# A change to a kernel

A Trainium2 kernel in raw Bass. Each change is traced through the code before it is run; then its result is given, and at the end why.

## The inputs

From the reference program:

~~~python
D_MODEL = 1024
BATCH = 1
SEQ = 256
DEPTH = 2
CTX_LEN = 256
GRID_W = 64
EPS = 1e-6
SSM_WIDTH = 512
SSM_GROUP = 16
SSM_GROUPS = SSM_WIDTH // SSM_GROUP
SSM_STATE = 64
DT_MIN = 0.001
DT_MAX = 0.1
RET_WIDTH = 512
RET_HEADS = 4
RET_HEAD_DIM = RET_WIDTH // RET_HEADS
RET_CHUNK = 128
ROPE_BASE = 10000.0
PEER_HEADS = 8
PEER_NKEYS = 128
PEER_EXPERTS = PEER_NKEYS * PEER_NKEYS
PEER_DKEY = 128
PEER_TOPK = 16
PEER_BLOCK = 128
IN_COLS = SSM_WIDTH + 4 * RET_WIDTH + 2 * D_MODEL
IN_SPLITS = (SSM_WIDTH, SSM_WIDTH + RET_WIDTH, SSM_WIDTH + 2 * RET_WIDTH,
             SSM_WIDTH + 3 * RET_WIDTH, SSM_WIDTH + 4 * RET_WIDTH,
             SSM_WIDTH + 4 * RET_WIDTH + D_MODEL)
kernel_name = "hybrid_s5_retention_peer_diffusion_trunk"
~~~

The reference program's inputs, by name, type and shape:

~~~text
x: float32 [1, 256, 1024]
c: float32 [1, 1024]
ctx: float32 [1, 256, 1024]
c_ctx: float32 [1024]
w_mod: float32 [2, 1024, 6144]
b_mod: float32 [2, 6144]
norm1_g: float32 [2, 1024]
norm2_g: float32 [2, 1024]
w_in: float32 [2, 1024, 4608]
ssm_B_re: float32 [2, 32, 64, 16]
ssm_B_im: float32 [2, 32, 64, 16]
ssm_C_re: float32 [2, 32, 16, 64]
ssm_C_im: float32 [2, 32, 16, 64]
ssm_D: float32 [2, 512]
ssm_lam_re_f: float32 [2, 32, 64]
ssm_lam_im_f: float32 [2, 32, 64]
ssm_log_dt_f: float32 [2, 32]
ssm_lam_re_b: float32 [2, 32, 64]
ssm_lam_im_b: float32 [2, 32, 64]
ssm_log_dt_b: float32 [2, 32]
w_ssm_glu: float32 [2, 512, 2048]
ret_decay_f: float32 [2, 4]
ret_decay_b: float32 [2, 4]
w_ret_up: float32 [2, 512, 1024]
w_out: float32 [2, 1024, 1024]
peer_w_q: float32 [2, 1024, 1024]
peer_sub_keys: float32 [2, 8, 2, 128, 64]
peer_u: float32 [2, 16384, 1024]
peer_v: float32 [2, 16384, 1024]
final_norm_g: float32 [1024]
~~~

## The kernel

This version passes the check below. Parts that the changes do not touch are left out, as marked.

~~~python
import math
from contextlib import ExitStack
import concourse.bass as bass
import numpy as np
from concourse import mybir
P = 128
DM = 1024
KD = DM // P
CTX, SEQ = 256, 256
TL = CTX + SEQ
DEPTH = 2
SSM = 512
# ... lines 13 to 21 left out
RING = 4
# ... lines 23 to 26 left out
S5_ITER = 4
# ... lines 28 to 38 left out
C_POW, C_DIAG = 660, 677
C_PAIR = 693
C_N = 757
# ... lines 42 to 44 left out
N_BMOD, N_G, N_FG, N_LAM, N_DEC, N_D, N_C = 0, 96, 128, 136, 328, 344, 360
N_N = 376
# ... lines 47 to 53 left out
LANES = DEPTH * NG
B_FRE, B_FIM, B_BRE, B_BIM, B_RE, B_IM, B_CRE, B_CIM = range(8)
STAGES = [("mod", 0, 0)]
for _l in range(DEPTH):
    STAGES += [("norm1", _l, 0), ("front", _l, 0), ("s5", _l, 0), ("ret", _l, 0), ("merge", _l, 0)]
    for _h in ((1, 0) if _l < DEPTH - 1 else (1,)):
# ... lines 60 to 72 left out
def dense_tokens(l):
    return 384 if l < DEPTH - 1 else 192
def gathers(l):
    return NK if l < DEPTH - 1 else NK // 2
# ... lines 77 to 82 left out
def units_of(stage):
    return {"mod": EARLY, "front": FRONT_UNITS + LATE * (stage[1] == 0), "s5": 4 * S5_ITER, "ret": DIST_UNIT,
# ... lines 85 to 109 left out
def spills_before(st):
    return sum(dense_tokens(s[1]) // 8 for s in STAGES[:STAGES.index(st)] if s[0] == "gates" and s[1] < DEPTH - 1)
def next_route(st):
    return ("norm2", 0, 0) if st == ("route", 0, 1) else None
def routes_by(l):
    return 2 if l < DEPTH - 1 else 3
# ... lines 116 to 119 left out
        self.eng, self.sem, self.n, self.extra = eng, sem, 0, None
# ... lines 121 to 133 left out
def build_program(nc, a, until=None):
    stages = STAGES if until is None else STAGES[:until]
    ctx = ExitStack()
    with ctx:
        def sb(name, shape, dt=F32, on=ctx):
            return on.enter_context(nc.sbuf_tensor(name, shape, dt))
        def sem(name):
            return ctx.enter_context(nc.semaphore(name))
        lend = ExitStack()
        xT = sb("xT", [P, KD, TL], on=lend)
        lend.close()
        lend = ExitStack()
        hLo0 = sb("hLo0", [P, KD, TL], F32R, on=lend)
        lend.close()
        lend = ExitStack()
        hot = sb("hot", [P, 4, 2, 4, P], on=lend)
        lend.close()
        ehi = sb("ehi", [P, 4, DM], F32R)
        cst = sb("cst", [P, C_N])
        par = sb("par", [P, N_N])
        s5p = sb("s5p", [P, 6, LANES])
        lg = sb("lg", [P, DEPTH * 2 * RH])
        modT = sb("modT", [P, DEPTH, 6, KD, 2])
        gain = sb("gain", [P, DEPTH, 2, KD, 2])
        lend = ExitStack()
        ring = sb("ring", [P, RING, SLOT], on=lend)
        lend.close()
# ... lines 161 to 167 stand in the diff
        lend.close()
        lend = ExitStack()
        hHi = sb("hHi", [P, KD, TL], F32R, on=lend)
        lend.close()
        ugH = sb("ugH", [P, 2 * CT, TL], F32R, on=mix)
        lend = ExitStack()
        uT = sb("uT", [P, CT, TL], on=lend)
        lend.close()
        uL = sb("uL", [P, CT, TL], F32R, on=mix)
        vN = sb("vN", [P, TL // P, SSM], on=mix)
        kT = sb("kT", [P, RH, TL], on=mix)
        lend = ExitStack()
        pj = sb("pj", [P, 24, TL], on=lend)
        lend.close()
        lend = ExitStack()
        hiP = sb("hiP", [P, KD, TL], F32R, on=lend)
        loP = sb("loP", [P, KD, TL], F32R, on=lend)
        lend.close()
        lend = ExitStack()
        sb("w_space", [P, 16, TL], on=lend)
        wX = sb("wX", [P, 2, SLOT], F32R, on=lend)
        lend.close()
        lend = ExitStack()
        sb("q_space", [P, RH, TL], on=lend)
        gL = sb("gL", [P, RH, TL], F32R, on=lend)
        lend.close()
        sb("pj_space", [P, 24, TL], on=mix)
        qT, gT, gsT, grT = pj[:, 0:4, :], pj[:, 4:8, :], pj[:, 8:16, :], pj[:, 16:24, :]
        sub = ExitStack()
# ... lines 197 to 199 left out
        sub.close()
        sub = ExitStack()
# ... lines 202 to 204 left out
        sub.close()
        sub = ExitStack()
# ... lines 207 to 213 left out
        lend = ExitStack()
        hs1 = sb("hs1", [P, KD, TL], on=lend)
        lend.close()
        lend = ExitStack()
        hLo1 = sb("hLo1", [P, KD, TL], F32R, on=lend)
        lend.close()
        wk = sb("wk", [P, 2, 8, P], on=sub)
        kbar = sb("kbar", [P, 2, 240], on=sub)
        mk = sb("mk", [P, 8, P], on=sub)
        late = ExitStack()
        mrowL = sb("mrowL", [P, 3 * DM], on=late)
        late.close()
# ... lines 226 to 232 left out
        sub.close()
        sub = ExitStack()
# ... lines 235 to 241 left out
        sub.close()
        sub = ExitStack()
        mL = sb("mL", [P, KD, TL], F32R, on=sub)
        sub.close()
        sub = ExitStack()
# ... lines 247 to 251 left out
        sub.close()
        mix.close()
        peer = ExitStack()
        first = ExitStack()
        h2a = sb("h2a", [P, KD, 2, 384], F32R, on=first)
        idxA = sb("idxA", [P, 3, 384], on=first)
        first.close()
        first = ExitStack()
# ... lines 260 to 264 left out
        first.close()
# ... lines 266 to 269 left out
        over = ExitStack()
        spill = sb("spill", [P, 2, NK - NEAR, 8], on=over)
        over.close()
        over = ExitStack()
# ... lines 274 to 280 left out
        last_ = ExitStack()
        gateA = sb("gateA", [P, 384 // 8, NEAR, 8], on=last_)
        last_.close()
        gateB = sb("gateB", [P, NK, 192], on=over)
        zeros = sb("zeros", [P, P], on=over)
        over.close()
        over = ExitStack()
# ... lines 288 to 311 left out
        over.close()
        over = ExitStack()
        yout = sb("yout", [P, 3, DM], on=over)
        sq3 = sb("sq3", [P, KD, 256], on=over)
        over.close()
        over = ExitStack()
        fout = sb("fout", [P, KD, 256], on=over)
        over.close()
        peer.close()
        ps = ctx.enter_context(nc.psum_tensor("ps", [P, 8, 512], F32))
# ... lines 322 to 328 left out
        stored = sem("stored")
        used = [sem(f"used{s}") for s in range(RING)]
        dve_own, act_own = sem("dve_own"), sem("act_own")
        cond_zero, cond_ready, mod_row, mod_col, mod_done = sem("cond_zero"), sem("cond_ready"), sem("mod_row"), sem("mod_col"), sem("mod_done")
        mod_out = sem("mod_out")
# ... lines 334 to 341 stand in the diff
        sq_ready, mean_ready, std_ready, h_ready = sem("sq_ready"), sem("mean_ready"), sem("std_ready"), sem("h_ready")
        h_scaled = sem("h_scaled")
        proj_out = sem("proj_out")
        phase_ready, table_ready = sem("phase_ready"), sem("table_ready")
        nth_ready = sem("nth_ready")
# ... lines 347 to 375 left out
        ident = cst[:, C_ID:C_ID + P]
        hL = pj[:, 0:KD, 0:CTX]
        iota = cst[:, C_IOTA:C_IOTA + P]
        eps = cst[:, C_EPS:C_EPS + 1]
# ... lines 380 to 386 left out
        def unit_used(eng, u, i=None, per=0):
            n = u // RING + 1
            eng.wait_ge(used[u % RING], n if i is None else i * (per // RING) + n)
# ... lines 390 to 408 left out
        def layer_width(l):
            return (0, TL) if l < DEPTH - 1 else (CTX, TL)
        def peer_tiles(l):
            if l < DEPTH - 1:
# ... lines 413 to 419 left out
        def _(sp):
            sp.dma_start(cst[:, :], a["consts"]).then_inc(const_in, 16)
            sp.dma_start(par[:, :], a["params"]).then_inc(const_in, 16)
            sp.dma_start(xT[:, :, :], a["x_t"]).then_inc(const_in, 16)
            def load(u, src, i=None, per=0):
                n = u // RING
                if i is None:
                    if n >= 1:
                        sp.wait_ge(used[u % RING], n)
                else:
                    sp.wait_ge(used[u % RING], i * (per // RING) + n)
                w = src.shape[-1]
                sp.dma_start(ring[:, u % RING, 0:w], src).then_inc(unit_in[u % RING], 16)
            def stream(u, src, count):
# ... lines 434 to 437 left out
                with sp.Fori(0, turns_) as i:
                    for k in range(RING):
                        load(u + head + k, src[bass.ds(i * RING + (head + k), 1)].rearrange("o p n -> (o p) n"), i, RING)
            def load_in(l, k, i=None):
                e, n = BASE[("experts", l, 0)] + k, units_before(("experts", l, 0)) + k - RING
                if i is not None:
                    sp.wait_ge(a_ready, i * RING + (n + 1))
                    src = a["experts"][l, bass.ds(i * RING + k, 1)].rearrange("o p n -> (o p) n")
                else:
                    if k >= RING:
                        sp.wait_ge(a_ready, n + 1)
                    else:
                        sp.wait_ge(used[e % RING], e // RING)
                    src = a["experts"][l, k]
                sp.dma_start(ring[:, e % RING, 0:DM], src[:, 0:DM]).then_inc(u_in[e % RING], 16)
            def load_out(l, k, i=None):
                e = BASE[("experts", l, 0)] + k
                sp.wait_ge(used[e % RING], e // RING if i is None else i + e // RING)
                src = a["experts"][l, k] if i is None else a["experts"][l, bass.ds(i * RING + k, 1)].rearrange("o p n -> (o p) n")
                sp.dma_start(ring[:, e % RING, DM:2 * DM], src[:, DM:2 * DM]).then_inc(unit_in[e % RING], 16)
# ... lines 458 to 462 left out
            def experts_turns(l, first, n):
                with sp.Fori(0, n) as i:
# ... lines 465 to 472 left out
            for st in stages:
# ... lines 474 to 477 left out
                elif kind == "front":
# ... lines 479 to 481 left out
                            for m in (2 * k, 2 * k + 1):
                                load(u + late_at(m), a["w_mod"][0, EARLY + m])
                    sp.wait_ge(h_ready, KD * (norms_before(("norm1", l, 0)) + 1))
                    sp.dma_start(mcst[:, :], a["mixer_consts"]).then_inc(mcst_in, 16)
# ... lines 486 to 492 stand in the diff
                        for b in range(T8):
                            src = scratch.rearrange("(j r) g x -> r g j x", j=4)[0:16, :, :, 16 * b:16 * b + P]
                            dst = mk[16 * b:16 * b + 16, :, :].rearrange("p (g j) x -> p g j x", g=2)
                            sp.dma_start(dst, src).then_inc(m_in, 16)
# ... lines 497 to 501 left out
                    for i in range(1, S5_ITER):
                        load(u + 4 * i + 1, a["w_side"][l, 3 * i])
                        load(u + 4 * i + 2, a["w_side"][l, 3 * i + 1])
                        if i + 1 < S5_ITER:
# ... lines 506 to 513 left out
                elif kind == "route":
                    stream(u, a["w_q"][l], WQ_UNITS)
                    if h == 1:
                        sp.wait_ge(h_ready, KD * (norms_before(("norm2", l, h)) + 1))
                        sp.dma_start(keys[:, :, :], a["keys"][l]).then_inc(keys_in, 16)
# ... lines 519 to 523 left out
                elif kind == "gates" and l < DEPTH - 1:
                    gb = groups_before(st)
                    experts_begin(l)
                    with sp.Fori(0, dense_tokens(l) // 16) as i:
                        for b in range(2):
                            count(sp, gate_ready, i * 4 + (gb + 2 * b + 2))
                            sp.dma_start(a["gate_scratch"][bass.ds(i * 2 + b, 1)].rearrange("o p n t -> (o p) n t"),
                                         spill[:, b, :, :]).then_inc(spill_out[b], 16)
                elif kind == "experts" and l < DEPTH - 1:
                    back = a["gate_scratch"].rearrange("m p n t -> p m n t")
                    load_in(l, RING)
                    for b in range(NEAR // BACK):
                        experts_turns(l, RING + BACK * b, BACK // RING)
                        s_ = slice(BACK * b, BACK * (b + 1))
                        for parity in range(2):
                            sp.wait_ge(spill_out[parity], 8 * spills_before(st))
                        count(sp, w_ready, units_before(st) + BACK * (b + 1))
                        sp.dma_start(gateA[:, :, s_, :], back[:, :, s_, :]).then_inc(gate_back, 16)
# ... lines 542 to 548 left out
                elif kind == "final":
                    sp.wait_ge(fin_ready, KD)
                    sp.dma_start(a["out"], fout[:, :, :]).then_inc(stored, 16)
                    sp.wait_ge(stored, 16)
        @block.gpsimd
        def _(pool):
# ... lines 555 to 558 left out
            for st in stages:
# ... lines 560 to 570 left out
                elif kind == "gates":
# ... lines 572 to 574 left out
                    if l == DEPTH - 1:
# ... lines 576 to 598 left out
                elif kind == "front" and l:
                    pool.wait_ge(nat_low, l + 1)
                    pool.wait_ge(proj_out, 18 * l + 3)
                    pool.tensor_tensor(hL, hHi[:, :, CTX:TL].bitcast(F32), hLo1[:, :, CTX:TL].bitcast(F32),
                                       ALU.add).then_inc(h_rebuilt, 1)
# ... lines 604 to 607 left out
        def _(pe):
            pe.wait_ge(const_in, 48)
            def mm(out, w, x, start, stop, **k):
                return pe.matmul(out, w, x, start=start, stop=stop, **k)
            def norm_mean(st, sqb, w):
                n = norms_before(st)
                for k in range(KD):
                    pe.wait_ge(sq_ready, KD * n + k + 1)
                    last = mm(ps[:, mean_bank(st), 0:w], cst[:, C_ONES_D:C_ONES_D + P], sqb[:, k, :], k == 0, k == KD - 1)
                last.then_inc(mean_ready, 1)
            def mod_row_of(v, n, bank, cond, i=0):
# ... lines 619 to 625 left out
                last.then_inc(used[v % RING], 1)
# ... lines 627 to 630 left out
            def mod_columns(l, s0, s1, row, bank, begin=0):
                count(pe, mod_row, l * MOD_UNITS + MOD_UNITS // 6 * s1)
                for c in range(s0 * KD, s1 * KD):
                    at = (c - begin * KD) * P
                    last = mm(ps[:, bank, 2 * c:2 * c + 2], row[:, at:at + P], cst[:, C_SEL:C_SEL + 2], True, True)
                last.then_inc(mod_col, 1)
            for st in stages:
                kind, l, h = st
                u = BASE[st]
                if kind == "mod":
                    norm_mean(("norm1", 0, 0), hT, TL)
                    pe.wait_ge(cond_ready, 1)
                    mod_rows(u, 0, 0, EARLY, 0, cond0)
# ... lines 644 to 651 left out
                elif kind == "front":
                    for k in range(FRONT_UNITS):
# ... lines 654 to 698 left out
                        last.then_inc(used[f % RING], 1)
                        if l == 0:
                            if k == 1:
                                pe.wait_ge(proj_out, 1)
                            for m in (2 * k, 2 * k + 1):
                                mod_row_of(u + late_at(m), EARLY + m, 4 + m % 4, cond0)
                    if l == 0:
                        mod_columns(0, 2, 5, mrowL, 6, 2)
                elif kind == "s5":
# ... lines 708 to 710 left out
                    def chunks(i):
                        n = 4 * l + i
                        pe.wait_ge(ys_ready, max(n - 1, 0))
                        for g in range(8):
                            for h_ in range(2):
                                rows = unat[:, 8 * i + g, :, :].rearrange("p r c -> p (r c)")
                                last = mm(ps[HALF * (1 - h_):HALF * (1 - h_) + HALF, 7, NC * g:NC * g + NC], rows,
                                          ident[:, h_::2], True, True)
                        last.then_inc(u2_ps, 1)
                    def weights(i, c):
# ... lines 721 to 723 left out
                            pe.wait_ge(s_taken, n)
                        pe.wait_ge(w_copied, 2 * n + c)
                        for g in range(8):
                            last = pe.transpose(ps[:, 4 + g // 4, (g % 4) * P:(g % 4) * P + P], qk[:, c, g, :], ident)
                        last.then_inc(w_ps, 1)
# ... lines 729 to 734 stand in the diff
                                for c in range(2):
                                    for j in range(4):
                                        g = 4 * g2 + j
# ... lines 738 to 745 stand in the diff
                        pe.wait_ge(u2_copied, n + 1)
                        for c in range(2):
                            for g in range(8):
                                for d in range(2):
# ... lines 750 to 752 left out
                    def read(i):
                        n = 4 * l + i
                        pe.wait_ge(m_in, 128 * (n + 1))
# ... lines 756 to 763 left out
                    def columns(i):
                        n = 4 * l + i
                        pe.wait_ge(yn_ready, n + 1)
                        if i + 1 < S5_ITER:
# ... lines 768 to 770 left out
                        for t in range(T8):
                            for h_ in range(2):
                                last = mm(ps[HALF * h_:HALF * h_ + HALF, 7, NC * t:NC * t + NC], ynat[:, t, :],
                                          ident[:, NC * h_:NC * h_ + NC], True, True)
                        last.then_inc(yt_ps, 1)
                    def side(k, i):
# ... lines 777 to 796 left out
                        last.then_inc(used[v % RING], 1)
                    def rotated():
                        pe.wait_ge(s_taken, 4 * (l + 1))
                        pe.wait_ge(proj_out, 18 * l + FRONT_UNITS + 2)
                        for j, src in enumerate((qT, kT)):
                            if j:
                                pe.wait_ge(ys_ready, 4 * (l + 1))
                            for hd in range(RH):
                                last = mm(ps[:, 4 + 2 * j + hd // 2, (hd % 2) * 256:(hd % 2) * 256 + 256],
                                          cst[:, C_PERM:C_PERM + P], src[:, hd, CTX:TL], True, True)
# ... lines 807 to 813 left out
                    for i in range(S5_ITER):
                        ahead = i + 1 < S5_ITER
# ... lines 816 to 839 left out
                elif kind == "ret":
# ... lines 841 to 873 left out
                    def means(half):
                        pe.wait_ge(osq_ready, 2 * l + half + 1)
                        for j in range(2 * blocks):
                            hd, t = 2 * half + j // blocks, lo + (j % blocks) * P
                            last = mm(ps[0:8, 3 + 3 * half, 0:P], cst[:, C_STRIP + 7 - j:C_STRIP + 15 - j], osq[:, hd, t:t + P],
                                      j == 0, j == 2 * blocks - 1)
                        last.then_inc(omean_ready, 1)
                    def spread(half):
                        pe.wait_ge(orstd_ready, 2 * l + half + 1)
                        for j in range(2 * blocks):
                            t = lo + (j % blocks) * P
                            last = mm(ps[:, 4 + 2 * half + j // blocks, t:t + P], ident[0:2 * blocks, j:j + 1].to_broadcast([2 * blocks, P]),
# ... lines 886 to 890 left out
                elif kind == "merge":
# ... lines 892 to 897 left out
                    def products(j, parts):
# ... lines 899 to 909 left out
                        if 2 in parts:
                            last.then_inc(used[(u + j) % RING], 1)
# ... lines 912 to 922 left out
                    for j in range(OUT_UNITS):
# ... lines 924 to 936 left out
                        last.then_inc(used[v % RING], 1)
                elif kind == "route":
                    p = passes_before(st)
                    def queries(k, u=u, p=p, h=h):
# ... lines 941 to 950 left out
                        last.then_inc(used[(u + k) % RING], 1)
# ... lines 952 to 994 left out
                    for tb in range(2 if h else 1):
                        for k in range(3):
                            last = pe.transpose(ps[:, tb, k * P:(k + 1) * P], pick[:, tb, k, :], ident)
# ... lines 998 to 1009 left out
                elif kind == "experts":
# ... lines 1011 to 1015 left out
                    def clear(b):
                        mm(ps[:, b, :].rearrange("p (a n) -> p a n", a=2), nil[:, 0:P],
                           nil.unsqueeze(1).to_broadcast([P, 2, 256]), True, False)
# ... lines 1019 to 1034 left out
                    def down(k, i, end=False):
# ... lines 1036 to 1050 left out
                        if end:
                            prev.then_inc(used[v % RING], 1)
                            last.then_inc(y_ready, 1)
                        else:
                            last.then_inc(used[v % RING], 1)
# ... lines 1056 to 1065 left out
                    if l:
                        pe.wait_ge(y_copied, 5)
                        pair = cst[:, C_PAIR:C_PAIR + 64]
                        for d in range(KD):
                            s_, o = slice(d * P, (d + 1) * P), ps[:, 4 + d // 2, (d % 2) * 256:(d % 2) * 256 + 256]
                            pe.transpose(o[:, 0:P], yout[:, 0, s_], ident)
# ... lines 1072 to 1075 left out
                    else:
                        pe.wait_ge(y_copied, 3)
                        for d in range(KD):
                            s_ = slice(d * P, (d + 1) * P)
                            for q, part in enumerate((yout[:, 2, s_], yg[:, s_], yout[:, 0, s_], yout[:, 1, s_])):
                                last = pe.transpose(ps[:, d, q * P:(q + 1) * P], part, ident)
                            last.then_inc(y_col, 1)
        @block.scalar
        def _(act):
# ... lines 1085 to 1125 left out
            def filled(cond, n):
                act.wait_ge(cond_zero, n)
                act.activation(cond[:, :, 0:2], par[:, N_C:N_C + 16].rearrange("p (k b) -> p k b", b=2), ACT.Copy
                               ).then_inc(cond_ready, 1)
            def mod_rows(u, row, first, n, bank):
                with act.Fori(0, n // RING) as i:
                    for k in range(RING):
                        unit_used(act, u + k, i, RING)
                        act.activation(row[:, bass.ds(i * (256 * RING) + 256 * (first + k), 256)],
                                       ps[:, bank + k, 0:256], ACT.Copy).then_inc(mod_row, 1)
            def merge_high(l, n):
                v = BASE[("merge", l, 0)] + n
                arrived(act, v)
                if n >= 2:
                    unit_used(act, v - 2)
                w = merge_width(n)
                act.activation(mwH[:, n % 2, 0:w], ring[:, v % RING, 0:w], ACT.Copy).then_inc(mwh_ready, 1)
            for st in stages:
                kind, l, h = st
                u = BASE[st]
                if kind == "mod":
                    own.link(act.activation(par[:, N_C:N_C + 16], par[:, N_C:N_C + 16], ACT.Silu))
                    filled(cond0, 1)
                    squares(("norm1", 0, 0), hT, 0, TL)
                    own.link(act.activation(lg[:, :], par[:, N_DEC:N_DEC + 16], ACT.Exp))
                    own.link(act.activation(lg[:, :], lg[:, :], ACT.Copy, scale=-1.0))
                    act.activation(sp_(S_DT), par[:, N_LAM + 128:N_LAM + 192], ACT.Exp).then_inc(s5_lam, 1)
# ... lines 1153 to 1155 left out
                    act.activation(sp_(S_COS), sp_(S_T2), ACT.Sin, scale=-1.0,
                                   bias=cst[:, C_HPI:C_HPI + 1]).then_inc(s5_trig, 1)
# ... lines 1158 to 1172 left out
                elif kind == "front":
                    front_high(l, 1)
                    in_order(l)
                    for k in range(FRONT_UNITS):
                        unit_used(act, u + front_at(l, k))
# ... lines 1178 to 1193 left out
                        if l == 0:
                            for m in (2 * k, 2 * k + 1):
                                unit_used(act, u + late_at(m))
# ... lines 1197 to 1200 left out
                        if k == 0:
                            act.wait_ge(pow_arg, l + 1)
                            own.link(act.activation(pw[:, 0, :, :], phase[:, :, :], ACT.Abs))
                            act.activation(pw[:, 0, :, :], pw[:, 0, :, :], ACT.Sin, scale=-TWO_PI_IN, bias=cst[:, C_HPI:C_HPI + 1])
# ... lines 1205 to 1207 left out
                    if l == 0:
                        act.wait_ge(mod_col, 2)
                        act.activation(mcol[:, :], ps[:, 6, 2 * 2 * KD:2 * 5 * KD], ACT.Copy).then_inc(mod_out, 1)
                elif kind == "s5":
                    lo, hi = layer_width(l)
                    w_ = hi - lo
                    def tables(i):
# ... lines 1215 to 1219 left out
                        act.activation(cos, cos, ACT.Sin, scale=-TWO_PI_IN,
                                       bias=cst[:, C_HPI:C_HPI + 1])
                        act.activation(tab[:, 1, :, :].rearrange("p g (a b) -> p (g a) b", b=16), phase[:, :, 0:16], ACT.Sin, scale=TWO_PI_IN
                                       ).then_inc(table_ready, 1)
                    def weights_out(i, c):
                        n = 4 * l + i
                        act.wait_ge(w_ps, 2 * n + c + 1)
                        act.activation(wk[:, c, :, :].rearrange("p g x -> p (g x)"),
# ... lines 1228 to 1234 stand in the diff
                    def chunks_out(i):
                        n = 4 * l + i
                        act.wait_ge(u2_ps, n + 1)
                        act.activation(u2[:, 0, :, :].rearrange("p g c -> p (g c)"), ps[:, 7, :], ACT.Copy)
                        act.activation(u2[:, 1, :, :].rearrange("p g (h c) -> p (g h) c", h=2),
# ... lines 1240 to 1252 left out
                    def side_out(k, i):
                        unit_used(act, u + 4 * i + 1 + k)
# ... lines 1255 to 1277 left out
                    for i in range(S5_ITER):
                        ahead = i + 1 < S5_ITER
# ... lines 1280 to 1341 left out
                elif kind == "merge":
# ... lines 1343 to 1348 left out
                    for j in range(MERGE_UNITS):
                        unit_used(act, u + j)
# ... lines 1351 to 1359 left out
                elif kind == "route":
# ... lines 1361 to 1366 left out
                    if l == DEPTH - 1:
                        act.wait_ge(h_ready, KD * (norms_before(("norm2", l, h)) + 1))
                        act.activation(h2d[:, :, :].rearrange("p c (s t) -> p c s t", s=2),
                                       h2T[:, :, 192:256].unsqueeze(2).to_broadcast([P, KD, 2, 64]), ACT.Copy
                                       ).then_inc(h2d_ready, 1)
                    def queries_out(k, u=u):
                        unit_used(act, u + k)
# ... lines 1374 to 1388 left out
                    if not h or l == DEPTH - 1:
# ... lines 1390 to 1400 left out
                    if l == DEPTH - 1:
# ... lines 1402 to 1440 left out
                elif kind == "experts":
# ... lines 1442 to 1462 left out
                    def step(k, i, ahead):
                        arrived(act, u + k, i, RING)
                        unit_used(act, u + k - 2, i, RING)
# ... lines 1466 to 1487 left out
        def _(dve):
# ... lines 1489 to 1508 left out
            def mod_tables(l, s0, s1, src, n_done):
                dve.wait_ge(mod_col, n_done)
                b = par[:, N_BMOD + 48 * l + KD * s0:N_BMOD + 48 * l + KD * s1].unsqueeze(2).to_broadcast([P, KD * (s1 - s0), 2])
                last = v.tensor_tensor(modT[:, l, s0:s1, :, :].rearrange("p s k c -> p (s k) c"),
                                       src.rearrange("p (a c) -> p a c", c=2), b, ALU.add)
                for n in range(2):
                    if s0 <= 3 * n + 1 < s1:
                        link(last)
                        g = par[:, N_G + 16 * l + 8 * n:N_G + 16 * l + 8 * n + 8].unsqueeze(2).to_broadcast([P, 8, 2])
                        link(v.tensor_scalar(gain[:, l, n, :, :], modT[:, l, 3 * n + 1, :, :], 1.0, None, ALU.add))
# ... lines 1519 to 1533 left out
            for st in stages:
                kind, l, h = st
                u = BASE[st]
                if kind == "mod":
                    v.memset(cond0[:, :, :], 0.0).then_inc(cond_zero, 1)
                    lr, li = par[:, N_LAM:N_LAM + 64], par[:, N_LAM + 64:N_LAM + 128]
# ... lines 1540 to 1544 left out
                    for part in (TP1, TP2, TP3):
                        link(v.scalar_tensor_tensor(sp_(S_TH), sp_(S_K), -part, sp_(S_TH), ALU.mult, ALU.add))
# ... lines 1547 to 1550 left out
                    link(v.scalar_tensor_tensor(sp_(S_RLO), sp_(S_RHI), -TP1, sp_(S_TH), ALU.mult, ALU.add))
                    link(v.scalar_tensor_tensor(sp_(S_RLO), sp_(S_RHI), -TP2, sp_(S_RLO), ALU.mult, ALU.add))
# ... lines 1553 to 1559 left out
                    link(v.tensor_scalar(sp_(S_COS), sp_(S_COS), -1.0, None, ALU.add))
                    link(v.tensor_tensor(sp_(S_T0), lr, lr, ALU.mult))
                    link(v.tensor_tensor(sp_(S_T1), li, li, ALU.mult))
                    link(v.tensor_tensor(sp_(S_T0), sp_(S_T0), sp_(S_T1), ALU.add))
# ... lines 1564 to 1566 left out
                    link(v.tensor_tensor(sp_(S_T0), sp_(S_T0), sp_(S_T1), ALU.add))
# ... lines 1568 to 1574 left out
                elif kind == "norm1":
                    normed(st, rs1, TL, None, 0, lambda k, s: gain[:, l, 0, k, s:s + 1], h_scaled)
                    front_low(l, 0)
                    for k in range(KD):
                        dve.wait_ge(h_ready, KD * norms_before(st) + k + 1)
                        for side in range(2):
                            s_ = slice(256 * side, 256 * side + 256)
                            last = v.scalar_tensor_tensor(by_four(loP[:, k, :], s_), by_four_of(scaled(l, k, s_)),
                                                          modT[:, l, 0, k, side:side + 1], by_four(hiP[:, k, :], s_).bitcast(F32),
                                                          ALU.add, ALU.subtract)
# ... lines 1585 to 1587 left out
                    for k in range(KD):
                        for side in range(2):
                            s_ = slice(256 * side, 256 * side + 256)
                            last = v.scalar_tensor_tensor(low_part(l, k, s_), scaled(l, k, s_), modT[:, l, 0, k, side:side + 1],
                                                          hHi[:, k, s_].bitcast(F32), ALU.add, ALU.subtract)
# ... lines 1593 to 1603 left out
                elif kind == "final":
                    normed(st, rs2, 256, fout, CTX, lambda k, s: par[:, N_FG + k:N_FG + k + 1], fin_ready)
                elif kind == "front":
                    lanes = slice(l * NG, (l + 1) * NG)
                    kk = cst[:, C_POW:C_POW + 17].unsqueeze(1).to_broadcast([P, NG, 17])
                    wide = lambda k: s5p[:, k, lanes].unsqueeze(2).to_broadcast([P, NG, 17])
# ... lines 1610 to 1616 left out
                    link(v.tensor_tensor(phase[:, :, :], phase[:, :, :], tmp, ALU.add))
# ... lines 1618 to 1622 left out
                    br, bi = (s5p[:, k, lanes].unsqueeze(2).to_broadcast([P, NG, 9]) for k in (S_BR, S_BI))
# ... lines 1624 to 1630 left out
                    link(v.tensor_tensor(pi, x2, x3, ALU.add))
                    for k in range(3, FRONT_UNITS):
                        front_low(l, k)
                elif kind == "s5":
# ... lines 1635 to 1637 left out
                    def group(k, i):
                        return s5p[:, k, NG * l + 8 * i:NG * l + 8 * i + 8].unsqueeze(2).to_broadcast([P, 8, NC])
                    def phases(i):
                        n = 4 * l + i
                        t = mcst[:, M_T:M_T + NC].unsqueeze(1).to_broadcast([P, 8, NC])
# ... lines 1643 to 1651 left out
                        link(v.tensor_tensor(ph, ph, four(tmp), ALU.add))
                        v.tensor_scalar(ph, ph, 0.5, -0.5, ALU.min, ALU.max).then_inc(phase_ready, 1)
                    def kernel_in(i):
# ... lines 1655 to 1657 left out
                        br, bi = (bc_part(v_, k).rearrange("p (g c) -> p g c", c=16).unsqueeze(2).to_broadcast([P, 8, 8, 16])
                                  for k in (B_RE, B_IM))
                        pr, pi = (pw[:, c, 8 * i:8 * i + 8, 0:8].unsqueeze(3).to_broadcast([P, 8, 8, 16]) for c in range(2))
# ... lines 1661 to 1667 left out
                        v.tensor_tensor(q1, q1, x1, ALU.add).then_inc(q_ready, 1)
                        dve.wait_ge(q_ready, n + 1)
                    def kernel_out(i):
                        n, v_ = 4 * l + i, u + 4 * i
                        dve.wait_ge(yn_ps, n)
                        for at, k in ((0, 8), (8, 1)):
                            cr, ci = (bc_part(v_, m).rearrange("p (g c) -> p g c", c=16).unsqueeze(2).to_broadcast([P, 8, k, 16])
                                      for m in (B_CRE, B_CIM))
                            pr, pi = (pw[:, c, 8 * i:8 * i + 8, 8 + at:8 + at + k].unsqueeze(3).to_broadcast([P, 8, k, 16])
# ... lines 1677 to 1683 left out
                            link(v.tensor_tensor(x1, ci, pr, ALU.mult))
                            v.tensor_tensor(g0, g0, x0, ALU.subtract)
                            last = v.scalar_tensor_tensor(g1, g1, -1.0, x1, ALU.mult, ALU.subtract)
                            if at:
                                last.then_inc(g_ready, 1)
# ... lines 1689 to 1702 stand in the diff
                        v.memset(rst[:, :, 0:1], 0.0)
                        v.tensor_copy(rst[:, :, 1:NC], r8[:, 8 * i:8 * i + 8].unsqueeze(2).to_broadcast([P, 8, NC - 1]))
                        dve.wait_ge(table_ready, n + 1)
                        dve.wait_ge(s_ps, n + 1)
                        v.memset(gst[:, :, :, 0:1], 0.0)
# ... lines 1708 to 1716 left out
                        v.tensor_tensor(gr, gr, x[0][:, :, 1:NC], ALU.add)
                        link(v.tensor_tensor(gi, gi, x[1][:, :, 1:NC], ALU.subtract))
                        for c in range(2):
                            flat = gst[:, c, :, :].rearrange("p g c -> p (g c)")
                            last = v.tensor_tensor_scan(flat, scr[:, 2, :], flat, 0.0,
                                                        ALU.mult, ALU.add)
# ... lines 1723 to 1729 left out
                        for c, op in ((0, ALU.subtract), (1, ALU.add)):
                            v.tensor_tensor(hx[f, c, :, :], x[2 * c][f], x[2 * c + 1][f], op)
                            last = v.tensor_tensor(rev(hx[b, c, :, :])[:, :, ::-1], rev(x[2 * c][b]), rev(x[2 * c + 1][b]), op)
                        last.then_inc(hx_ready, 1)
                        dve.wait_ge(hx_ready, n + 1)
# ... lines 1735 to 1743 stand in the diff
                            kernel_in(i + 1)
                        states(i)
                        if not l:
                            side_low(3 * i + 1)
                        if ahead:
                            phases(i + 1)
                            if not early:
                                kernel_in(i + 1)
                        if not l:
                            side_low(3 * i + 2)
                        if ahead:
# ... lines 1755 to 1761 stand in the diff
                    arrived(dve, u)
                    dve.wait_ge(ys_ready, 4 * (l + 1))
                    for hd in range(RH):
                        b = (2 * l + 1) * RH + hd
                        last = v.tensor_scalar(dtmp[:, hd, :], dist[:, 1, :], lg[:, b:b + 1], None, ALU.mult)
                    link(last)
                    for hd in range(RH):
                        f = 2 * l * RH + hd
                        last = v.scalar_tensor_tensor(decay[:, hd, 0, :], dist[:, 0, :], lg[:, f:f + 1], dtmp[:, hd, :],
                                                      ALU.mult, ALU.add)
                    last.then_inc(decay_arg, 1)
                    for j, src in enumerate((qT, kT)):
                        dve.wait_ge(rope_ps, 2 * l + j + 1)
                        cos = mcst[:, M_COS:M_COS + 256].unsqueeze(1).to_broadcast([P, RH, 256])
                        sin = mcst[:, M_SIN:M_SIN + 256].unsqueeze(1).to_broadcast([P, RH, 256])
# ... lines 1777 to 1779 left out
                        v.tensor_tensor(src[:, :, CTX:TL], src[:, :, CTX:TL], oT[:, :, 0:256], ALU.add).then_inc(roped, 1)
                        dve.wait_ge(roped, 2 * l + j + 1)
                    dve.wait_ge(decay_ready, l + 1)
                    v.tensor_tensor(decay[:, :, 1, :], decay[:, :, 1, :], dtmp[:, :, :], ALU.add).then_inc(used[u % RING], 1)
                    scale = P ** -0.5
                    for hd in range(RH):
                        b = 3 * ((hd + 1) % 2)
                        dve.wait_ge(score_ps, l * RH + hd + 1)
                        if hd == 0:
                            unit_used(dve, u)
# ... lines 1790 to 1833 left out
                elif kind == "merge":
# ... lines 1835 to 1840 left out
                    for j in range(MERGE_UNITS):
                        dve.wait_ge(sg_ready, KD * l + j + 1)
                        unit_used(dve, u + j)
# ... lines 1844 to 1846 left out
                        v.tensor_tensor(mT[:, j, 0:w_], mt1[:, j % 2, 0:w_], mt2[:, j % 2, 0:w_], ALU.add).then_inc(m_ready, 1)
# ... lines 1848 to 1853 left out
                    for j in range(OUT_UNITS):
                        unit_used(dve, u + MERGE_UNITS + j)
                        if j + 2 < OUT_UNITS:
                            merge_low(l, MERGE_UNITS + j + 2)
                        for t in range(2):
                            for side in range(lo // CTX, 2):
                                k = 2 * j + t
                                xs = xT[:, k, CTX * side:CTX * side + 256]
                                last = v.scalar_tensor_tensor(
                                    xs, ps[:, out_bank(j) + t, CTX * side - lo:CTX * side - lo + 256],
                                    modT[:, l, 2, k, side:side + 1], xs, ALU.mult, ALU.add)
                        last.then_inc(x_ready, 1)
                elif kind == "route":
# ... lines 1867 to 1870 left out
                    for hd in range(NH + 1):
# ... lines 1872 to 1891 left out
                        if key:
                            one, two = top[:, :, 2 * hd, :], top[:, :, 2 * hd + 1, :]
                            for r0, r1, cols, at in CAND_ROWS:
                                n_, shape = (r1 - r0) * cols, [P, 2, r1 - r0, cols]
                                last = v.tensor_tensor(
                                    cand[:, :, at:at + n_].rearrange("p t (a b) -> p t a b", b=cols),
                                    one[:, :, r0:r1].unsqueeze(3).to_broadcast(shape),
                                    two[:, :, 0:cols].unsqueeze(2).to_broadcast(shape), ALU.add)
# ... lines 1900 to 1902 left out
                    link(v.tensor_copy(g3, b3[:, :, 0:1].to_broadcast([P, 2 * NH, TOPK])))
# ... lines 1904 to 1910 left out
                    v.tensor_scalar(placei[:, 0, :], place[:, :], -8.0, 0.0, ALU.add, ALU.max)
                    link(v.tensor_scalar(placei[:, 1, :], place[:, :], -24.0, 0.0, ALU.add, ALU.max))
# ... lines 1913 to 1915 left out
                    link(v.scalar_tensor_tensor(ra, place[:, :], -48.0, ra, ALU.add, ALU.max))
                    w0, w1 = sc[:, 0, 0:2, :].rearrange("p a n -> p (a n)"), sc[:, 0, 2:4, :].rearrange("p a n -> p (a n)")
                    v.tensor_scalar(w0, ra, 8.0, 8.0, ALU.mult, ALU.add)
                    link(v.tensor_scalar(w1, ra, 4.0, 24.0, ALU.mult, ALU.add))
                    link(v.scalar_tensor_tensor(w0, ra, 16.0, w0, ALU.mult, ALU.min))
                    link(v.scalar_tensor_tensor(w1, ra, 48.0, w1, ALU.add, ALU.min))
# ... lines 1922 to 1925 left out
                    for k, c in ((TOPK // 2, slice(0, hw)), (TOPK, slice(hw, 2 * hw))):
                        last = v.tensor_tensor(eq[:, :, 0:k, c], rank[:, :, c].unsqueeze(2).to_broadcast([P, 2, k, hw]),
                                               nth[:, 0:k, c].unsqueeze(1).to_broadcast([P, 2, k, hw]), ALU.is_equal)
# ... lines 1929 to 1933 left out
                    tops = topf[:, :, :, :, :].rearrange("p s k t h -> p (s k) (t h)").unsqueeze(2)
                    late_ = eq[:, :, :, hw:2 * hw].rearrange("p s k (j m) -> p (s k) j m", j=TOPK // 2)
                    v.tensor_tensor(late_, late_, tops.to_broadcast([P, 2 * TOPK, TOPK // 2, 2 * NH]), ALU.mult)
                    for s_ in range(2):
                        early = eq[:, s_, 0:TOPK // 2, 0:hw].rearrange("p k (j m) -> p k j m", j=TOPK // 2)
                        part = tops[:, TOPK * s_:TOPK * s_ + TOPK // 2]
                        last = v.tensor_tensor(early, early, part.to_broadcast([P, TOPK // 2, TOPK // 2, 2 * NH]), ALU.mult)
                    link(last)
                    link(v.tensor_tensor(eq[:, :, 0:8, hw:2 * hw], eq[:, :, 0:8, hw:2 * hw], eq[:, :, 8:16, hw:2 * hw], ALU.add))
                    for n in (4, 2):
                        link(v.tensor_tensor(eq[:, :, 0:n, :], eq[:, :, 0:n, :], eq[:, :, n:2 * n, :], ALU.add))
                    if p:
                        dve.wait_ge(pick_ps, p)
                    for s_ in range(2):
                        last = v.tensor_tensor(pick[:, :, s_, :].rearrange("p t (j h) -> p t j h", h=NH),
                                               eq[:, s_, 0, :].rearrange("p (j t h) -> p t j h", t=2, h=NH),
                                               eq[:, s_, 1, :].rearrange("p (j t h) -> p t j h", t=2, h=NH), ALU.add)
                    dve.wait_ge(exp_out, p + 1)
                    link(v.tensor_reduce(ssum[:, :], b3, AX_X, ALU.add))
                    link(v.reciprocal(ssum[:, :], ssum[:, :]))
                    for tb in range(2):
                        last = v.tensor_tensor(pick[:, tb, 2, :].rearrange("p (k h) -> p h k", h=NH), best[:, tb, :, :],
                                               ssum[:, NH * tb:NH * tb + NH].unsqueeze(2).to_broadcast([P, NH, TOPK]),
                                               ALU.mult)
                    last.then_inc(pick_ready, 1)
                    if not h or l == DEPTH - 1:
                        dve.wait_ge(pick_ready, p + 1)
                        v.tensor_copy(gval[:, :], pick[:, 1, 2, :])
                        link(v.scalar_tensor_tensor(place[:, 0:P], pick[:, 1, 0, :], float(NK), pick[:, 1, 1, :],
                                                    ALU.mult, ALU.add))
# ... lines 1964 to 1967 left out
                elif kind == "gates":
# ... lines 1969 to 1974 left out
                    for n in range(dense_tokens(l) // 4):
                        g, k = n % 4, 4 * n + 2
                        count(dve, gate_ps, gb + n - 3)
                        v.tensor_tensor(hot[:, g, 1, 0:2, :], row.unsqueeze(1).to_broadcast([P, 2, P]),
                                        idxT[:, 1, 4 * n:4 * n + 2].unsqueeze(2).to_broadcast([P, 2, P]), ALU.is_equal
# ... lines 1980 to 1982 left out
                        v.tensor_tensor(hot[:, g, 0, :, :], row.unsqueeze(1).to_broadcast([P, 4, P]),
                                        idxT[:, 0, 4 * n:4 * n + 4].unsqueeze(2).to_broadcast([P, 4, P]), ALU.is_equal
# ... lines 1985 to 2176 left out
~~~

## The check

Each version is built for the chip and then run in the instruction-level simulator with its race detector on. The run must end, and the outputs must be finite and agree with the reference within bounds. A version can fail by a data race, a semaphore race, a deadlock, NaN or inf, wrong values, a read of memory that it has not written, or a refusal by the build. The simulator fills memory that was never written with NaN and refuses most reads of bytes that still belong to an earlier tile. The race detector takes semaphore waits and drains, with what follows from them, as order. Queue order serves between TensorE's matmuls and transposes, except in the row-tile case below; on another engine it does not order a compute instruction's write after an earlier compute instruction's read, whatever the distance. It also counts as data races, when nothing orders them, two engines on one PSUM bank and 32-partition quadrant, reads included; two matmuls from different row tiles of one tiling mode into one bank and quadrant; and two Pool instructions in which different Q7 cores both read or both write the same 16 partitions, the cores being counted from each operand's start partition. A wait on an engine's compute instruction covers its earlier compute instructions. Most reads of SBUF or PSUM bytes last written under another tensor's name are refused, padding included.

## Change 1, to the kernel above

~~~diff
--- before.py
+++ after.py
@@ -161,7 +161,10 @@
         elo = sb("elo", [P, RING, SLOT], F32R)
         mix = ExitStack()
         mcst = sb("mcst", [P, M_N], on=mix)
-        cond0 = sb("cond0", [P, KD, 32], on=mix)
+        lend = ExitStack()
+        cond0 = sb("cond0", [P, KD, 32], on=lend)
+        lend.close()
+        dsk = sb("dsk", [P, 2 * DEPTH * S5_ITER, 16], on=mix)
         mcol = sb("mcol", [P, 48], on=mix)
         lend = ExitStack()
         hT = sb("hT", [P, KD, TL], on=lend)
@@ -334,8 +337,7 @@
         s5_lam, s5_angle, s5_trig = sem("s5_lam"), sem("s5_angle"), sem("s5_trig")
         pow_arg, pow_trig = sem("pow_arg"), sem("pow_trig")
         q_ready, g_ready, w_ps, w_copied = sem("q_ready"), sem("g_ready"), sem("w_ps"), sem("w_copied")
-        k_ps, k_copied, kbar_ready, k_out, m_in = (
-            sem("k_ps"), sem("k_copied"), sem("kbar_ready"), sem("k_out"), sem("m_in"))
+        d_ready, k_copied, k_out, m_in = sem("d_ready"), sem("k_copied"), sem("k_out"), sem("m_in")
         u2_ps, u2_copied, s_ps, s_taken, hx_ready = (
             sem("u2_ps"), sem("u2_copied"), sem("s_ps"), sem("s_taken"), sem("hx_ready"))
         yn_ps, yn_ready, yt_ps = sem("yn_ps"), sem("yn_ready"), sem("yt_ps")
@@ -486,7 +488,7 @@
                 elif kind == "s5":
                     def taps(i):
                         n = 4 * l + i
-                        sp.wait_ge(kbar_ready, n + 1)
+                        sp.wait_ge(k_copied, n + 1)
                         scratch = a["k_scratch"][n]
                         sp.dma_start(scratch, kbar[:, :, :]).then_inc(k_out, 16)
                         sp.wait_ge(k_out, 16 * (n + 1))
@@ -729,6 +731,7 @@
                     def taps(i):
                         n, v = 4 * l + i, u + 4 * i
                         pe.wait_ge(g_ready, n + 1)
+                        pe.wait_ge(d_ready, l + 1)
                         pe.wait_ge(yn_ready, n)
                         for g2 in range(2):
                             for pos, at, w, kern in ((0, 16, 112, B_BRE), (7, 128, 16, B_RE), (8, 0, 112, B_FRE)):
@@ -738,8 +741,13 @@
                                         b_ = ring[:, v % RING, (kern + c) * P + 16 * g:(kern + c) * P + 16 * g + 32]
                                         o = g2 * 256 + 16 * pos
                                         last = mm(ps[32 * j:32 * j + 32, 6, o:o + w], b_, gk[:, c, g, at:at + w],
-                                                  c == 0, c == 1)
-                        last.then_inc(k_ps, 1)
+                                                  c == 0, c == 1 and pos != 7)
+                                if pos == 7:
+                                    for j in range(4):
+                                        o = g2 * 256 + 16 * pos
+                                        mm(ps[32 * j:32 * j + 32, 6, o:o + 16], ident[:, 32 * j:32 * j + 32],
+                                           dsk[:, 2 * n + g2, :], False, True)
+                        last.then_inc(used[v % RING], 1)
                     def drive(i):
                         n = 4 * l + i
                         pe.wait_ge(w_copied, 2 * (n + 1))
@@ -1228,7 +1236,7 @@
                                        ps[:, 4:6, :].rearrange("p b x -> p (b x)"), ACT.Copy).then_inc(w_copied, 1)
                     def taps_out(i):
                         n = 4 * l + i
-                        act.wait_ge(k_ps, n + 1)
+                        unit_used(act, u + 4 * i)
                         act.wait_ge(k_out, 16 * n)
                         src = ps[:, 6, :].rearrange("p (g x) -> p g x", g=2)[:, :, 0:240]
                         act.activation(kbar[:, :, :], src, ACT.Copy).then_inc(k_copied, 1)
@@ -1689,14 +1697,10 @@
                             else:
                                 link(last)
                         dve.wait_ge(g_ready, n + 1)
-                    def skip(i):
-                        n = 4 * l + i
-                        dve.wait_ge(k_copied, n + 1)
-                        for g2 in range(2):
-                            d = par[:, N_D + 2 * n + g2:N_D + 2 * n + g2 + 1]
-                            k0 = kbar[:, g2, 112:128]
-                            last = v.scalar_tensor_tensor(k0, cst[:, C_DIAG:C_DIAG + 16], d, k0, ALU.mult, ALU.add)
-                            last.then_inc((used[(u + 4 * i) % RING], kbar_ready)[g2], 1)
+                    def skips():
+                        dve.wait_ge(mod_col, 2)
+                        v.tensor_tensor(dsk[:, :, :], cst[:, C_DIAG:C_DIAG + 16].unsqueeze(1).to_broadcast([P, 16, 16]),
+                                        par[:, N_D:N_D + 16].unsqueeze(2).to_broadcast([P, 16, 16]), ALU.mult).then_inc(d_ready, 1)
                     def states(i):
                         n = 4 * l + i
                         rst = scr[:, 2, :].rearrange("p (g c) -> p g c", c=NC)
@@ -1735,9 +1739,9 @@
                     phases(0)
                     kernel_in(0)
                     kernel_out(0)
+                    skips()
                     if not l:
                         side_low(0)
-                    skip(0)
                     for i in range(S5_ITER):
                         ahead, early = i + 1 < S5_ITER, l > 0 and i > 0
                         if ahead and early:
@@ -1755,7 +1759,6 @@
                             kernel_out(i + 1)
                             if not l:
                                 side_low(3 * i + 3)
-                            skip(i + 1)
                 elif kind == "ret":
                     lo, hi = layer_width(l)
                     dist = slot(u, 4, 512)
~~~

### Trace

**Step 1. Inventory, in the diff's order.**
- `cond0` moves to a stack closed at once; `dsk` [P, 16, 16] takes its place on `mix`.
- Semaphores `k_ps` and `kbar_ready` go; `d_ready` comes.
- SP `taps` waits `k_copied` instead of `kbar_ready`.
- PE `taps` waits `d_ready`, adds identity matmuls at `pos == 7` into bank 6, and increments `used[v % RING]` instead of `k_ps`.
- ACT `taps_out` waits through `unit_used(act, u + 4 * i)`.
- DVE `skip(i)`, which added the diagonal to `kbar` and incremented `used` and `kbar_ready`, goes; `skips()` writes `dsk` once per layer after `kernel_out(0)`.

**Step 2. Space and names.** `cond0` takes 8·32·4 = 1024 bytes per partition. `dsk` has 2·2·4 = 16 rows of 16 fp32, also 1024 bytes. So `mcol` and everything after it keep their addresses, and `dsk` lies exactly over `cond0`.

**Step 3. Can DVE write `dsk` while `cond0` is still in use?** Printed users of `cond0` are the DVE memset, the ACT fill, `mod_rows` in "mod", and `mod_row_of(..., cond0)` in front of layer 0. After those PE issues `mod_columns(0, 2, 5, mrowL, 6, 2)`, whose last matmul increments `mod_col`. ACT's own `act.wait_ge(mod_col, 2)` before copying `mcol` shows that this is the second increment. `skips` opens with `dve.wait_ge(mod_col, 2)`. That wait covers all earlier PE reads, and PE itself waited `cond_ready`, so the fill is covered too. Left-out lines might use `cond0` later; none printed does.

**Step 4. Layer 1 of `dsk`.** After layer 0 the peer tiles overlay `mix`, and `mod_col >= 2` is already true. Is the second write ordered? DVE gets there after `norm1` of layer 1, which needs the expert outputs copied, transposed and added into x. It has also run `phases(0)`, reading `mcst`, loaded only after the norm's `h_ready`. The peer matmul reads lie before that chain, as do the PE reads of `dsk` in layer 0. `skips()` is called for both l, so all 1024 bytes are again written under the name `dsk` before PE's `d_ready >= 2`. There is no stale-name read.

**Step 5. Operands of `skips`.** `C_DIAG:C_DIAG + 16` is 677..692, broadcast as [P, 16, 16]; `N_D:N_D + 16` is 344..359, broadcast along the last dim. Both are SBUF operands from partition 0, so the unequal-quadrant hazard does not arise. Row 2n + g2 with n = 4l + i runs from 0 to 15, the scalar index of the removed code.

**Step 6. Does the new matmul accumulate?** Take g2 = 0, j = 2. Position 0: c = 0 starts, clears bits in bank 6 for partitions 64–95, writes columns 0–111; c = 1 adds. Position 7: c = 0 starts and clears again, writes 112–127; c = 1 adds with stop false. The `if pos == 7` block then issues `mm(ps[64:96, 6, 112:128], ident[:, 64:96], dsk[:, 2 * n, :], False, True)`.

The Trainium skill's PSUM page says that a `first_mm` clears the whole bank on the quadrants written, and that a matmul without it adds where the bit is set. Could another start fall between? Starts for j = 3 touch partitions 96–127; position 8 begins only after the block. The bits at 112–127 are set, so it adds. Position 8 then clears bits, not data. For g2 = 1 the offset is 256 + 112 = 368, the same pattern.

Value: ident[:, 64:96].T @ dsk gives row m = dsk[64 + m], which is diag[64 + m]·d[64 + m]. This lands in `kbar[:, g2, 112:128]`, exactly where `skip` added it. Shapes are K = 128, M = 32, N = 16, both fp32, output in column tile j like its neighbours.

**Step 7. Which instruction carries `used`?** The identity matmuls do not assign `last`. At the end `last` is g2 = 1, pos = 8, c = 1, j = 3, truly the final matmul. The TensorE page of the Trainium skill has matmuls complete in program order, so ACT's wait covers the bank.

**Step 8. Is slot v released too early?** Its printed readers are `kernel_in`, `kernel_out` (`bc_part(v_, ...)`) and the PE taps. `kernel_out` increments `g_ready` on its final instruction, and PE waits `g_ready >= n + 1` before tapping. All DVE reads are therefore done when PE increments `used`. There is still one increment per unit: DVE's went, PE's came. The unit four later increments only after its load, which waited this value, so no other increment can meet ACT's wait.

**Step 9. Orders that `skip` used to supply.** `skip(i)` made DVE wait `k_copied`, holding back `g_ready` of the next iteration. Can PE taps for n + 1 now overwrite bank 6 while ACT still reads it?
- PE waits `yn_ready >= n + 1`. That follows `read` of iteration n, which waits `m_in >= 128 * (n + 1)`; SP issues those DMAs after `k_out`, hence after `k_copied >= n + 1`. The bank is safe.
- `kbar`: ACT waits `k_out >= 16 * n` before rewriting; DVE no longer touches it.
- `mk`: the load for n follows `k_copied >= n + 1`, then taps(n), then `kernel_out(n)`, which waits `yn_ps >= n`; PE's earlier `read` is finished.
- `qk` in the early path (l = 1, i = 1): `kernel_in(2)` formerly ran behind `skip(1)`. Its opening lines are left out. It reads slot u + 8, whose load waits the `used` increment that taps(1) on PE now gives, so the arrival it needs carries nearly the former order. Whether `weights(1)` precedes taps(1) on PE is not printed.
- `gk`: `kernel_out` still waits `yn_ps >= n`.

**Step 10. Deadlock.** First trip: DVE runs phases, `kernel_in(0)`, `kernel_out(0)` (`g_ready` 1), then waits `mod_col` 2, which PE reaches at the end of front without needing DVE's s5 work; `d_ready` 1 frees taps(0), then `used`, ACT `k_copied`, SP `k_out`, `m_in`, `read`. Middle trip, n = 5: `d_ready` is 2 already, `yn_ready >= 5` comes from the trip before. Last, n = 7: the same, and the ring slot goes on to "ret". No cycle appears. Every printed waiter of `k_ps` and `kbar_ready` is rewritten.

**Step 11. Weighing.** No certain fault was found. The riskiest new access is DVE's write of `dsk` over `cond0`, closed by `dve.wait_ge(mod_col, 2)`; next is the reuse of bank 6 without `skip`, closed by `pe.wait_ge(yn_ready, n)`. The residue is in left-out lines: a late `cond0` user, or the PE order around `qk`, where a data race would be the likeliest form. The forecast is a pass.

Verdict before the run: it passes the check (chance of passing: 86 in 100).

### Result

The version passed the check. It also gave the right result on a Trainium2 chip.

## Why change 1 passed

A near version read memory that it had not written, or went out of bounds:

~~~text
RuntimeError: Attempt to read data for sbuf tensor dsk (id: 20) accessed memory that's potentially conflicting with
  - h2a (line 139, 
~~~

From that version to this one:

~~~diff
--- before.py
+++ after.py
@@ -165,5 +165,5 @@
         cond0 = sb("cond0", [P, KD, 32], on=lend)
         lend.close()
-        dsk = sb("dsk", [P, DEPTH * S5_ITER * 2, 16], on=mix)
+        dsk = sb("dsk", [P, 2 * DEPTH * S5_ITER, 16], on=mix)
         mcol = sb("mcol", [P, 48], on=mix)
         lend = ExitStack()
@@ -732,5 +732,5 @@
                         n, v = 4 * l + i, u + 4 * i
                         pe.wait_ge(g_ready, n + 1)
-                        pe.wait_ge(d_ready, 1)
+                        pe.wait_ge(d_ready, l + 1)
                         pe.wait_ge(yn_ready, n)
                         for g2 in range(2):
@@ -1740,6 +1740,6 @@
                     kernel_in(0)
                     kernel_out(0)
+                    skips()
                     if not l:
-                        skips()
                         side_low(0)
                     for i in range(S5_ITER):
~~~

`dsk` is allocated on `mix`, whose bytes are lent after layer 0 to the peer tiles: `mix.close()` is followed by `h2a` and the others. A table filled once would be gone when layer 1's taps read it. This version calls `skips()` outside `if not l`, so every layer refills all 16 rows. It also makes PE wait `pe.wait_ge(d_ready, l + 1)`, so layer 1's taps wait for the second fill, not the first.

The near version had `skips()` under `if not l` and waited `d_ready` for 1 only. Its first fill satisfied that wait in layer 1 too, and the simulator refused the read of `dsk` as conflicting with `h2a`. The read is likely that of the identity matmuls in layer 1's `taps`; the message names the tensors, not the instruction. The rule comes from the check: most reads of bytes last written under another tensor's name are refused.

The first fill lies over `cond0`, and `dve.wait_ge(mod_col, 2)` puts it after PE's printed reads there. The sum in bank 6 holds because the added matmul does not start a group and follows the `pos == 7` pair before position 8 starts. By the PSUM page it therefore adds where the bits are set.

The trace in hindsight. The forecast was right. Step 4 decided it: it saw the peer tiles overlay `mix` and that `skips()` runs for both layers before `d_ready >= 2`, exactly the two points on which the near version fails. Step 3 (a later `cond0` user) and step 9 (the order of `weights(1)` and taps(1) around `qk`, and the link from `yn_ready` to `read`) rested partly on left-out lines; the clean run under the race detector settles these doubts for this version's simulated run. The run on a Trainium2 chip gave the right result as well.

To carry over. When a per-layer computation is hoisted into a table, check whether the table's bytes are lent to other tensors between layers; if so, and the table stays there, it must be refilled in each layer and the reader ordered after that layer's refill, as here by a wait count that goes by layer.
